# A change to a kernel

A Trainium2 kernel in Tile. Each change is traced through the code before it is run; then its result is given, and at the end why.

## The inputs

From the reference program:

~~~python
D_MODEL = 1024
BATCH = 1
SEQ = 512
DEPTH = 2
N_MIXERS = 2
ATTN_PAIRS = ((128, 1), (512, 4), (2048, 16))
N_ATTN_GROUPS = len(ATTN_PAIRS)
HEADS_PER_GROUP = 8
HEAD_DIM = D_MODEL // HEADS_PER_GROUP
ATTN_WIDTH = HEADS_PER_GROUP * HEAD_DIM
QKV_WIDTH = N_ATTN_GROUPS * 3 * ATTN_WIDTH
N_ALIBI_HEADS = N_ATTN_GROUPS * HEADS_PER_GROUP
Q_BLOCK = 128
POOL_WINDOWS = (2, 4, 8, 16)
POOL_GROUPS = len(POOL_WINDOWS)
POOL_GROUP_DIM = D_MODEL // POOL_GROUPS
D_FF = ((8 * D_MODEL + 3 * 256 - 1) // (3 * 256)) * 256
N_ATTN_LAYERS = (DEPTH + 1) // 2
N_POOL_LAYERS = DEPTH // 2
RMS_EPS = 1e-6
kernel_name = "dilated_attn_pool_hybrid_trunk"
_drawn_inputs = setup_inputs
def setup_inputs(seed: int = 0) -> dict:
    key = jax.random.key(seed)
    ks = jax.random.split(key, 13)
    f32 = jnp.float32
    nA, nP = N_ATTN_LAYERS, N_POOL_LAYERS
    return {
        "x": jax.random.normal(ks[0], (BATCH, SEQ, D_MODEL), f32),
        "attn_norm": 1.0 + 0.02 * jax.random.normal(ks[1], (nA, D_MODEL), f32),
        "w_qkv": jax.random.normal(ks[2], (nA, D_MODEL, QKV_WIDTH), f32) * D_MODEL ** -0.5,
        "w_attn_out": jax.random.normal(ks[3], (nA, ATTN_WIDTH, D_MODEL), f32) * ATTN_WIDTH ** -0.5,
        "pool_norm": 1.0 + 0.02 * jax.random.normal(ks[4], (nP, D_MODEL), f32),
        "w_pool_in": jax.random.normal(ks[5], (nP, D_MODEL, D_MODEL), f32) * D_MODEL ** -0.5,
        "w_pool_group": jax.random.normal(ks[6], (nP, POOL_GROUPS, POOL_GROUP_DIM, POOL_GROUP_DIM), f32) * POOL_GROUP_DIM ** -0.5,
        "pool_scale": 0.5 + 0.1 * jax.random.normal(ks[7], (nP, D_MODEL), f32),
        "ffn_norm": 1.0 + 0.02 * jax.random.normal(ks[8], (DEPTH, D_MODEL), f32),
        "w_ffn_gate_up": jax.random.normal(ks[9], (DEPTH, D_MODEL, 2 * D_FF), f32) * D_MODEL ** -0.5,
        "w_ffn_down": jax.random.normal(ks[10], (DEPTH, D_FF, D_MODEL), f32) * D_FF ** -0.5,
        "final_norm": 1.0 + 0.02 * jax.random.normal(ks[11], (D_MODEL,), f32),
    }
def setup_inputs(seed=0):
    import zlib
    import numpy as np
    out = dict(_drawn_inputs(seed))
    spreads = {}
    factors = {'attn_norm': 4.712, 'pool_norm': 7.691, 'ffn_norm': 2.917, 'final_norm': 2.83}
    for name, (base, spread) in spreads.items():
        noise = np.random.default_rng([zlib.crc32(name.encode()), seed]).standard_normal(out[name].shape)
        drawn = base * np.exp(spread * noise) if base else spread * noise
        out[name] = __import__('jax').numpy.asarray(drawn.astype(out[name].dtype))
    for name, factor in factors.items():
        out[name] = (out[name] * factor).astype(out[name].dtype)
    return out
~~~

## The kernel

This version passes the check below. Parts that the changes do not touch are left out, as marked.

~~~python
from collections import deque
from contextlib import ExitStack
import concourse.bass as bass
import concourse.tile as tile
from concourse import mybir
from concourse._compat import with_exitstack
F32 = mybir.dt.float32
F32R = mybir.dt.float32r
AF = mybir.ActivationFunctionType
OP = mybir.AluOpType
AX = mybir.AxisListType
PSUM = bass.MemoryType.PSUM
P = 128
S = 512
D = 1024
KC = D // P
HEADS = 8
DFF = 2816
FC = DFF // P
EPS = 1e-6
SCALE = 128 ** -0.5
NT = S // P
NI = P // NT
G = P + NI
Y16 = NT * NT
QUARTERS = ([(j, j * NI, P) for j in (3, 2, 1, 0)] + [(j, 0, j * NI) for j in (3, 2, 1)]
            + [(j, P, G) for j in (0, 3, 2, 1)])
FAR = 3.0e38
SLOPES = [2.0 ** (-8.0 * i / 24) for i in range(1, 25)]
WINDOWS = (2, 4, 8, 16)
PAD = 16
NORMS = 6
NF = 4
H2 = S // 2
K2 = KC // 2
NPLAIN = (2, 3)
WARM = 5
NOUT = 3
NSOLO = 2
PARTS = ((0, 2, False), (2, 10, True), (10, 18, True), (18, 22, False))
ENDS = 5
AHEAD = 2
BY_HAND = {mybir.EngineType.DVE, mybir.EngineType.Activation}
BACK = {"blocks": 3, "sums": 7}
BUFS = {"w": 5, "half": 2, "raw": 4, "rawhalf": 2}
COLS = {"w": D, "half": D // 2, "raw": D, "rawhalf": D // 2}
LINE = 64
APART = 28
NEAR = 9
OPEN = 4
FIXED = NEAR + OPEN
SLOTS = 15
def units_of(n):
    return (n,) if n <= KC else (n // 2, n - n // 2)
QK = [(0, 0), (0, 1), (1, 0), (1, 1), (2, 0), (2, 1)]
PIN_ORDER = (6, 7, 4, 5, 2, 3, 0, 1)
@with_exitstack
def trunk(ctx: ExitStack, tc: tile.TileContext, xT, xN, norms, w_first, w_qk, w_qkp, w_v0, w_v0p, w_v12, w_out, w_outp, w_pair, w_down, w_dblock, w_pin, w_pgrp,
          consts, ident_in, invcnt_in, outT, outR):
    nc = tc.nc
    cpool = ctx.enter_context(tc.tile_pool(name="cpool", bufs=1))
    wpool = ctx.enter_context(tc.tile_pool(name="wpool", bufs=1))
    tmp = ctx.enter_context(tc.tile_pool(name="tmp", bufs=2))
    psum = ctx.enter_context(tc.tile_pool(name="psum", bufs=8, space=PSUM))
    def x_tile(k, name="x", dtype=F32):
        return cpool.tile([P, S], dtype, tag=f"x{k}", name=name)
    X = [x_tile(k) for k in range(KC)]
    nrm = cpool.tile([P, NORMS, KC], F32, name="nrm")
    ident = cpool.tile([P, P], F32, name="ident")
    ones = cpool.tile([P, 1], F32, name="ones")
    nhalf = cpool.tile([P, NT], F32, name="nhalf")
    def ps():
        return psum.tile([P, S], F32, tag="ps", name="ps")
# ... lines 74 to 76 left out
    def split(hi, lo, v):
        nc.scalar.activation(hi, v, AF.Copy)
        nc.vector.tensor_tensor(lo, v, hi.bitcast(F32), op=OP.subtract)
    def split_neg(hi, lo, v):
        nc.scalar.activation(hi, v, AF.Copy, scale=-1.0)
        nc.vector.scalar_tensor_tensor(lo, v, -1.0, hi.bitcast(F32), op0=OP.mult, op1=OP.subtract)
    rings = {ring: [] for ring in BUFS}
    class Held:
        def __init__(self, ring, shift=0):
            self.live = True
            n = COLS[ring]
            if ring in ("w", "half"):
                t = wpool.tile([P, 2 * n + LINE], F32R, tag=ring, name=ring, bufs=BUFS[ring])
                self.t = [t[:, shift + i * n:shift + (i + 1) * n] for i in range(2)]
            else:
                self.t = wpool.tile([P, n], F32, tag=ring, name=ring, bufs=BUFS[ring])
            rings[ring].append(self)
        def done(self):
            self.live = False
    def free(ring, n=1):
        old = rings[ring]
        return all(not t.live for t in (old[len(old) - BUFS[ring] + i] for i in range(n) if len(old) + i >= BUFS[ring]))
    class Plain:
        def __init__(self, *srcs, shift=0, lean=False):
            self.srcs, self.n, self.w, self.shift, self.lean = srcs, sum(src.shape[-1] * (src.shape[1] if len(src.shape) == 3 else 1) for src in srcs), None, shift, lean
            loads.append((self, {"raw": 1}, self.load))
            steps.append((self, "w", self.split))
        def views(self, t):
            o = 0
            for src in self.srcs:
                q = src.shape[1] if len(src.shape) == 3 else 1
                v = t[:, o:o + q * src.shape[-1]]
                yield v.rearrange("p (q c) -> p q c", q=q) if len(src.shape) == 3 else v, src
                o += q * src.shape[-1]
        def load(self):
            self.raw = Held("raw")
            for v, src in self.views(self.raw.t):
                nc.sync.dma_start(v, src)
        def split(self):
            self.w = Held("w", self.shift)
            hi, lo = (t[:, :self.n] for t in self.w.t)
            if self.lean:
                nc.scalar.activation(hi, self.raw.t[:, :self.n], AF.Copy)
                nc.scalar.activation(lo, hi.bitcast(F32), AF.Copy, scale=-1.0)
                for v, src in self.views(lo):
                    nc.gpsimd.dma_start(v, src.bitcast(F32R), accum_op=OP.add)
            else:
                split(hi, lo, self.raw.t[:, :self.n])
            self.raw.done()
    class Pair:
        def __init__(self, src, shift, back):
            self.src, self.shift, self.back, self.w = src, shift, back, {}
            self.n = src.shape[-1] // 4
            loads.append((self, {"raw": 2, "rawhalf": 1}, self.load))
        def steps(self):
            return [(self, "w", self.blocks), (self, "w", self.sums), (self, "w", self.more), (self, "half", self.last)]
        def load(self):
            n = self.n
            self.a, self.b, self.c = (Held(r).t[:, :c * n] for r, c in (("raw", 2), ("raw", 2), ("rawhalf", 1)))
            self.held = rings["raw"][-2], rings["raw"][-1], rings["rawhalf"][-1]
            nc.sync.dma_start(self.b, self.src[:, :2 * n])
            nc.sync.dma_start(self.a, self.src[:, n:3 * n])
            nc.sync.dma_start(self.c, self.src[:, :n])
            nc.gpsimd.dma_start(self.b.rearrange("p (a c) -> p a c", a=2),
                                self.src[:, None, 3 * n:].to_broadcast([P, 2, n]), accum_op=OP.add)
        def take(self, name, ring, raw):
            self.w[name] = w = Held(ring, self.shift)
            w.n = self.n
            split(*(t[:, :raw.shape[-1]] for t in w.t), raw)
        def blocks(self):
            self.take("b", "w", self.a)
        def sums(self):
            self.take("s", "w", self.b)
        def more(self):
            a, b, n = self.a, self.b, self.n
            nc.vector.tensor_add(a[:, :n], a[:, :n], b[:, :n])
            nc.vector.tensor_add(a[:, n:], a[:, n:], a[:, :n])
            self.held[1].done()
            self.take("m", "w", a)
            self.held[0].done()
        def last(self):
            self.take("l", "half", self.c)
            self.held[2].done()
    loads, steps, units = deque(), deque(), deque()
    turn, hold, barred = [0], [False], set()
    def pump(n=1, must=False):
        turn[0] += not must
        for i in range(n):
            while loads and all(free(r, c) for r, c in loads[0][1].items()):
                loads[0][0].issued = turn[0]
                loads.popleft()[2]()
            if not steps or not free(steps[0][1]) or ((hold[0] or steps[0][0] in barred) and not must):
                assert not must
                return
            unit, back = steps[0][0], BACK.get(steps[0][2].__name__)
            if not must and back and unit.back and turn[0] < unit.issued + back:
                return
            steps.popleft()[2]()
    def until(kind):
        done = False
        while not done:
            while loads and all(free(r, c) for r, c in loads[0][1].items()):
                loads[0][0].issued = turn[0]
                loads.popleft()[2]()
            assert free(steps[0][1]), (steps[0][1], [t.live for t in rings[steps[0][1]][-6:]], [x[2].__name__ for x in list(steps)[:8]], kind)
            f = steps.popleft()[2]
            done = f.__name__ == kind
            f()
    def pairs(*srcs, shift=LINE // 4, back=False):
        these = [Pair(src, shift, back) for src in srcs]
        for parts in zip(*(p.steps() for p in these)):
            steps.extend(parts)
        units.append((these,))
    def share(n, *srcs, shift=0, lean=False):
        unit = Plain(*srcs, shift=shift, lean=lean)
        each = unit.n // n
        units.extend([(unit, i * each, each, i == n - 1) for i in range(n)])
    def plain_gu(layer, j):
        src = w_pair[layer, j]
        share(1, src[:, S:3 * S], lean=True)
        share(1, src[:, 3 * S:], src[:, :S], lean=True)
    def plain(*srcs, lean=False):
        for src in srcs:
            share(1, src, lean=lean)
    for h in range(HEADS):
# ... lines 202 to 208 left out
        if h == 0:
            plain(w_v0[0], w_v0[1])
        elif h % 2 == 0:
            pairs(w_v0p[h // 2 - 1])
        else:
            pairs(w_v12[h // 2, 0], w_v12[h // 2, 1], shift=APART)
    plain(*[w_out[m] for m in range(NOUT)])
    pairs(w_outp[0], back=True)
    pairs(w_outp[1], back=True)
    plain(w_out[NOUT])
    def ffn_plan(layer):
        j = 0
        for i, (first, end, block) in enumerate(PARTS):
            while j < (end + block if first else NPLAIN[layer] + AHEAD):
                if j < NPLAIN[layer]:
                    plain_gu(layer, j)
                else:
                    pairs(w_pair[layer, j], shift=0, back=True)
                if j == NPLAIN[layer]:
                    barred.add(steps[-6 if layer == 0 else -1][0])
                    for q, n in ((steps, 4), (loads, 1)):
                        two = [q.pop() for i in range(n)][::-1]
                        one = q.pop()
                        q.extend([*two[:n // 2], one, *two[n // 2:]] if n > 1 else [*two, one])
                j += 1
            if block:
                for m in range(K2):
                    pairs(w_dblock[sum(p[2] for p in PARTS) * layer + sum(p[2] for p in PARTS[:i]), m],
                          shift=0, back=True)
            else:
                sizes = units_of(end - first)
                step = D // (sizes[0] * P) if len(sizes) == 1 else 1
                for m in range(0, KC, step):
                    o = first * P
                    for n in sizes:
                        share(step, w_down[layer, m:m + step, :, o:o + n * P].rearrange("q p c -> p q c"), lean=layer == 0 or first == 0,
                              shift=LINE // 4 * (layer == 1 and end == FC and m + step > KC - ENDS))
                        o += n * P
    ffn_plan(0)
    plain(*[w_pin[m] for m in PIN_ORDER], lean=True)
    ffn_plan(1)
    class Share:
        def __init__(self, held, o, n, last):
            self.t, self.whole, self.last = [t[:, o:o + n] for t in held.t], held, last
        def done(self):
            if self.last:
                self.whole.done()
    def weights():
        unit, *share = units.popleft()
        while unit.w is None:
            pump(must=True)
        return Share(unit.w, *share)
    class Product:
        def __init__(self, n, ins, w=None, keep=None):
            self.n, self.ins, self.done, self.p, self.w = n, ins, 0, ps(), w
            self.sizes, self.used = units_of(n), {}
            self.tiles, self.keep = keep or [], keep is not None
        def where(self, k):
            i = 0
            while k >= self.sizes[i]:
                k -= self.sizes[i]
                i += 1
            if i == len(self.tiles):
                self.tiles.append(weights())
            return self.tiles[i], k
        def add(self, ks, cols=slice(0, S), pos=None):
            for k in ks:
                if self.w:
                    w, c = self.w, k if pos is None else pos + k
                else:
                    held, c = self.where(k)
                    w = held.t
                    i = self.tiles.index(held)
                    self.used[i] = self.used.get(i, 0) + 1
                    if self.used[i] == self.sizes[i] and not self.keep:
                        held.done()
                s = slice(c * P, (c + 1) * P)
                mh, ml = self.ins(k)
                nc.tensor.matmul(self.p[:, cols], w[0][:, s], mh[:, cols], start=self.done == 0, stop=False)
                nc.tensor.matmul(self.p[:, cols], w[0][:, s], ml[:, cols], start=False, stop=False)
                self.done += 1
                nc.tensor.matmul(self.p[:, cols], w[1][:, s], mh[:, cols], start=False, stop=self.done == self.n)
            if not self.w:
                pump(2)
            return self
    room, taken = {}, {}
    def slot(name, dtype=F32R, apart=False, open=False, far=False):
        top, low = range(FIXED + SLOTS - 1, FIXED - 1, -1), range(FIXED, FIXED + SLOTS)
        near, loose = list(range(NEAR)), list(range(NEAR, FIXED))
        if "far" not in room:
            top = low = []
# ... lines 300 to 303 left out
        else:
            order = [*low, *near, *loose] if far else [*near, *low, *loose]
        i = next(i for i in order if i not in taken and (i in loose or taken.get(i + 1) is not False if apart else i in loose or not taken.get(i - 1)))
        if i in loose:
            taken[i] = None
            t = cpool.tile([P, 2 * S + LINE], dtype, tag=f"slot{i}", name=name, bufs=1)
# ... lines 310 to 314 left out
    room["near"] = cpool.tile([P, NEAR * 2 * S + LINE], F32R, name="near")
    held = {}
    def give(key):
        del taken[held.pop(key)]
    operand = {}
    def stream(layer):
        return lambda k: operand[layer, k]
    def product(layer):
        return Product(KC, stream(layer)).add(range(KC)).p
    acc = {}
    def squared(k):
        sq = tmp.tile([P, S], F32, name="sq", bufs=3)
        nc.scalar.activation(sq, X[k], AF.Square)
        return sq
    def summed_up(layer, sq):
        if layer in acc:
            nc.vector.tensor_add(sq, acc[layer], sq)
        acc[layer] = sq
    def square(layer, k):
        summed_up(layer, squared(k))
    def scaled(layer, k, hi, lo, on_dve=False):
        g = nrm[:, layer, k:k + 1]
        if on_dve:
            nc.vector.tensor_scalar(hi, X[k], g, None, op0=OP.mult)
        else:
            nc.scalar.activation(hi, X[k], AF.Copy, scale=g)
        nc.vector.scalar_tensor_tensor(lo, X[k], g, hi.bitcast(F32), op0=OP.mult, op1=OP.subtract)
        operand[layer, k] = hi, lo
    def noted(layer, k):
        held[layer, k], t = slot("h", open=layer == 2 and k == KC - 1)
        scaled(layer, k, t[:, 0], t[:, 1])
    def note(layer, k):
        if layer < 4:
            noted(layer, k)
        square(layer, k)
    def rstd(parts):
        nt = parts[0].shape[1] // P
# ... lines 352 to 357 left out
        v = tmp.tile([P, nt], F32, tag="var", name="var")
        nc.vector.tensor_scalar(v, pc[:, :nt], 1.0 / D, EPS, op0=OP.mult, op1=OP.add)
        r, n = tmp.tile([P, nt], F32, tag="rcol", name="rcol"), nt // 2
# ... lines 361 to 363 left out
    def spread(r):
        pr = ps()
        for t, c in enumerate(r):
            nc.tensor.matmul(pr[:, t * P:(t + 1) * P], c.to_broadcast([P, P]), ident,
                             start=True, stop=True)
        return pr
    def row_of(pr):
        row = tmp.tile([P, S], F32, name="row", bufs=1)
        nc.scalar.activation(row, pr, AF.Copy)
        return row
    def begin(n, layer, ks):
        return [Product(KC, stream(layer)).add(ks) for i in range(n)]
    def finish(lead, layer, now, behind, rest=()):
        for f, ks in now:
            f.add(ks)
        hold[0] = bool(behind)
        r = rstd([acc[layer]])
        for f, ks in behind:
            f.add(ks)
        if behind:
            until("blocks")
        else:
            lead += begin(1, layer, range(4))
            rest = [(lead[-1], range(4, KC))]
        row = row_of(spread(r))
        for f, ks in rest:
            f.add(ks)
        return row
    def both(t):
        return t.rearrange("p (a c) -> p a c", a=2)
    def by_block(t, a=slice(0, 2)):
        return t.rearrange("p (x y z) -> p y x z", y=Y16, z=2)[:, a.start * Y16 // 2:a.stop * Y16 // 2]
    def in_place(t, a=slice(0, 2)):
        return t[:, a.start * H2:a.stop * H2]
    def mult(dst, w, half, T, name, n=K2, on=False):
        for k in range(n):
            c = slice(half * w.n + k * P, half * w.n + (k + 1) * P)
            th, tl = T[name, k]
            nc.tensor.matmul(dst, w.t[0][:, c], th, start=k == 0 and not on, stop=False, skip_group_check=on)
            nc.tensor.matmul(dst, w.t[0][:, c], tl, start=False, stop=False, skip_group_check=on)
            nc.tensor.matmul(dst, w.t[1][:, c], th, start=False, stop=k == n - 1, skip_group_check=on)
    def part(unit, name):
        while name not in unit.w:
            pump(must=True)
        return unit.w[name]
    def seven(T, one, two, scratch, after={}, blocks=False):
        (unit,), = units.popleft()
        into, left, right = by_block if blocks else in_place, slice(0, 1), slice(1, 2)
        def again(v):
            return v.unsqueeze(1).to_broadcast([P, 2, H2])
        p1, p26, p45, p73 = ps(), ps(), ps(), ps()
        def behind(i):
            pump()
            for f in after.get(i, ()):
                f()
        w = part(unit, "b")
        mult(p1[:, :H2], w, 0, T, "11")
        first, sums = scratch("first"), scratch("sums")
        nc.scalar.copy(first[:, :H2], p1[:, :H2])
        behind(0)
        mult(p26[:, :H2], w, 1, T, "21")
        w.done()
        behind(1)
        w = part(unit, "s")
        mult(p45[:, H2:], w, 0, T, "1")
        behind(2)
        mult(p73[:, :H2], w, 1, T, "3")
        w.done()
        behind(3)
        w = part(unit, "m")
        mult(p26[:, H2:], w, 0, T, "2")
        nc.vector.tensor_add(into(one), p26, again(first[:, :H2]))
        behind(4)
        mult(p73[:, H2:], w, 1, T, "22")
        w.done()
        if blocks:
            for a in (left, right):
                nc.vector.tensor_add(in_place(sums, a), in_place(p73, a), into(one, right))
        else:
            nc.vector.tensor_add(sums, p73, again(one[:, H2:]))
        behind(5)
        w = part(unit, "l")
        mult(p45[:, :H2], w, 0, T, "4")
        w.done()
        nc.vector.tensor_sub(into(two), p45, again(sums[:, :H2]))
        nc.vector.tensor_sub(into(one, right), sums[:, H2:], p45[:, H2:])
        behind(6)
    def chained(T, one, two, scratch, n, inner=False, after={}):
        (unit,), = units.popleft()
        left, right = slice(0, H2), slice(H2, S)
        alpha, beta, gamma = (ps()[:, :H2] for i in range(3))
        ab, cd = scratch("first"), scratch("sums")
        a, b, c, d = ab[:, left], ab[:, right], cd[:, left], cd[:, right]
        def behind(i):
            pump()
            for f in after.get(i, ()):
                f()
        wb = part(unit, "b")
        mult(alpha, wb, 0, T, "11", n)
        nc.scalar.copy(a, alpha)
        behind(0)
        ws = part(unit, "s")
        mult(gamma, ws, 0, T, "1", n)
        nc.scalar.copy(d, gamma)
        behind(1)
        wm = part(unit, "m")
        mult(alpha, wm, 0, T, "2", n, on=True)
        nc.scalar.copy(b, alpha)
        behind(2)
        mult(beta, wb, 1, T, "21", n)
        wb.done()
        nc.vector.tensor_add(one[:, left], beta, a)
        behind(3)
        mult(alpha, ws, 1, T, "3", n, on=True)
        ws.done()
        nc.scalar.copy(c, alpha)
        nc.vector.tensor_sub(two[:, right], d, c)
        behind(4)
        mult(gamma, wm, 1, T, "22", n, on=True)
        wm.done()
        nc.vector.tensor_sub(one[:, right], b, gamma)
        behind(5)
        w = part(unit, "l")
        mult(alpha, w, 0, T, "4", n, on=True)
        w.done()
        if not inner:
            nc.scalar.activation(two[:, left], alpha, AF.Copy, scale=-1.0)
        behind(6)
        return alpha
    class Temp:
        def __init__(self):
            self.i, t = slot("temp", F32)
            self.t = t.rearrange("p e c -> p (e c)")
        def done(self):
            del taken[self.i]
    def normed(layer, k, row, h, t, chained=False):
        for i in range(2):
            c = k + i * K2
# ... lines 502 to 512 left out
    def halves_of(hi, lo):
        return [tuple(v[:, a * H2:(a + 1) * H2] for v in (hi, lo)) for a in range(2)]
    def in_a_row(t):
        return t.rearrange("p (y x z) -> p x y z", y=Y16, z=2)
    with tc.tile_pool(name="opool", bufs=1) as opool:
        early = [opool.tile([P, 2, S], F32R, tag=f"o{k}", name="early") for k in range(K2)]
        with tc.tile_pool(name="apool", bufs=1) as apool:
            const = apool.tile([P, 5 * P], F32, name="const")
            d0, d12, swap = const[:, :2 * G], (const[:, 2 * G:2 * G + P], const[:, 2 * G + P:3 * G]), const[:, 3 * G:3 * G + P]
            rows = {}
            QKV = {}
            A = {}
            def scaled_by(t, p, blocks):
                nc.vector.tensor_mul(by_block(t) if blocks else t, p, rows["row"])
            def evac(h, u, p):
                g, c = QK[u]
                t = apool.tile([P, S], F32, name=f"qk{g}{c}")
                scaled_by(t, p, g == 0)
                QKV[h, g, c] = t
            def values12(after={}):
                t = apool.tile([P, NT, 4 * P], F32, name="v12")
# ... lines 534 to 547 left out
                def done(name):
                    for u in unit:
                        u.w[name].done()
                def behind(i):
                    for f in after.get(i, ()):
                        f()
                def quarter(a, c):
                    return t[:, 2 * a:2 * a + 2, c * H2:(c + 1) * H2]
# ... lines 556 to 586 left out
            VT = []
            def turn_values(h):
                t = apool.tile([P, NT, 2 * P], F32, name="v0")
                for c in range(2):
                    p = ps()
                    for b in range(NT):
                        nc.tensor.transpose(blk(p, b), blk(VT[c], b), ident)
                    nc.scalar.copy(t[:, :, c * P:(c + 1) * P], p.rearrange("p (b d) -> p b d", b=NT))
                QKV[h // 2, 0, 2] = t
            def blk(t, b, n=1):
                return t[:, b * P:(b + n) * P]
            def scores0(h):
                q0, k0 = QKV[h, 0, 0], QKV[h, 0, 1]
                b0 = apool.tile([P, 2 * G], F32, name="b0")
                nc.gpsimd.tensor_scalar(b0, d0, -SLOPES[h], None, op0=OP.mult)
                b12 = apool.tile([P, G], F32, name="b12")
                for g, b in ((1, b12[:, :P]), (2, b12[:, P:])):
                    nc.gpsimd.tensor_scalar(b, d12[g - 1], -SLOPES[8 * g + h], None, op0=OP.mult)
                st = apool.tile([P, 2, 2, 2, NT], F32, name="st")
                nm = apool.tile([P, 2, NT], F32, name="nm")
                s0 = apool.tile([P, NT, G], F32, name="s0")
# ... lines 608 to 626 left out
            def scores12(h):
                b12, st, nm = A[h]["b12"], A[h]["st"], A[h]["nm"]
                s12 = apool.tile([P, NT, G], F32, name="s12")
# ... lines 630 to 647 left out
            def scatter(h):
                far = apool.tile([P, 2, 2 * NT, NT], F32, tag="b12", name="far")
                nc.vector.tensor_mul(far, A[h]["st"][:, 0, ::-1].rearrange("p a s b -> p a (s b)").unsqueeze(3)
                                     .to_broadcast([P, 2, 2 * NT, NT]), place[:, None, None].to_broadcast([P, 2, 2 * NT, NT]))
                A[h]["far"] = far.rearrange("p a s r -> p (a s) r")
            def merge(h):
                st, s0, s12, far = (A[h][name] for name in ("st", "s0", "s12", "far"))
                mx = apool.tile([P, 2, NT], F32, name="mx")
                ex = apool.tile([P, 2, 2, NT], F32, name="ex")
                dd = apool.tile([P, 2, 2, NT], F32, name="dd")
                co = apool.tile([P, 2, NT], F32, name="co")
# ... lines 659 to 676 left out
            def zero(t, n):
                nc.scalar.activation(t, ones.to_broadcast([P, n]), AF.Copy, scale=0.0)
            T0 = []
            def turn0(h):
                s0 = A[h]["s0"]
                if not T0:
                    T0.append(apool.tile([P, 2 * NT - 1, P], F32, name="t0"))
# ... lines 684 to 697 left out
            def turn12(h):
                s12 = A[h]["s12"]
                if not T12:
                    T12.append(apool.tile([P, 2, NT, P], F32, name="t12"))
# ... lines 702 to 713 left out
                def v0(b):
                    return blk(QKV[h // 2, 0, 2][:, b, :], h % 2)
# ... lines 716 to 729 left out
            late = [apool.tile([P, S], F32R, tag=tag, name="early") for tag in ("t0", "o0")]
            late12 = apool.tile([P, 2, S], F32R, tag="t12", name="early")
            latev = apool.tile([P, 4, S], F32R, tag="v12", name="early")
            U = ([(early[k][:, 0], early[k][:, 1]) for k in range(K2)]
# ... lines 734 to 736 left out
            class Room:
                def __init__(self):
                    self.t = apool.tile([P, 2 * S], F32, name="room")
# ... lines 740 to 759 left out
            def halve(h):
                if h < 3:
                    OP2[h] = tuple(apool.tile([P, S], F32R, tag=f"qk{h}{c}", name="oh") for c in range(2))
                else:
                    held["o", h], b = slot("oh", open=h in (3, 6))
                    OP2[h] = b[:, 0], b[:, 1]
                split(*OP2[h], o[h])
            def scratch(name):
                return apool.tile([P, S], F32, tag="scratch", name=name, bufs=3)
            nc.scalar.dma_start(nrm, norms)
            lead = [Product(KC, stream(0), w=(None, None)) for i in range(NF)]
            idle = apool.tile([P, H2], F32, tag="s0", name="idle")
# ... lines 772 to 802 left out
            rows["row"] = apool.tile([P, S], F32, tag="row", name="row")
            nc.scalar.activation(rows["row"], spread(rcol), AF.Copy)
            lead[-1].add(range(3, KC))
            def later(f, *a):
                return lambda: f(*a)
            def between(h, g):
                if g == 0:
                    return {1: [later(merge, h - 1)], 3: [later(turn_values, h - 1)] if h > 1 else []} if h % 2 else {
                        1: [later(output, h - 2)], 2: [later(merge, h - 1)]}
                if g == (2 if h == 1 else 1):
                    return {0: [later(turn0, h - 1)], 2 + h % 2: [later(turn12, h - 1)], 4: [later(scores0, h)]}
                return {} if h % 2 else {2: [later(output, h - 1)]}
            prepare(0)
            for u in range(NF):
# ... lines 817 to 821 left out
            place = apool.tile([P, NT], F32, name="place")
# ... lines 823 to 834 left out
            for h in range(1, HEADS):
                for g in range(3):
# ... lines 837 to 842 left out
                    else:
                        for c in range(2):
                            QKV[h, g, c] = apool.tile([P, S], F32, name=f"qk{g}{c}")
                        seven(T, QKV[h, g, 0], QKV[h, g, 1], scratch, between(h, g), g == 0)
                if h == 1:
                    O = [opool.tile([P, 2, S], F32, tag=f"o{k}", name="o") for k in range(K2)]
                    o.extend(O[h % K2][:, h // K2] for h in range(HEADS))
                if h % 2 == 0:
                    VT[:] = [apool.tile([P, S], F32, tag=tag, name="vt") for tag in ("row", "o0")]
                    seven(T, *VT, scratch, {3: [later(scores12, h)], 6: [later(scatter, h)]}, True)
                elif h < HEADS - 1:
                    QKV[h // 2, 12, 2] = values12({0: [later(scores12, h)], 4: [later(scatter, h)]})
                else:
                    QKV[h // 2, 12, 2] = values12({0: [later(scores12, h)], 1: [later(halve, 0), later(halve, 1)],
                                                   2: [later(scatter, h), later(halve, 2), later(halve, 3)],
                                                   3: [later(merge, h)],
                                                   4: [later(give, ("t", k, 0)) for k in range(2)]
                                                   + [later(halve, 4), later(halve, 5)]})
            for key in [key for key in held if key[0] in "ht"]:
                give(key)
# ... lines 863 to 866 left out
            def heads(h):
                return OP2[h]
# ... lines 869 to 872 left out
            turn12(last)
            lead.append(Product(HEADS, heads).add(range(last - 1)))
            output(last)
            halve(last)
            for f in lead:
                f.add([last - 1])
            lead.append(Product(HEADS, heads).add(range(last)))
            T2 = {}
            def summed(k):
                hq = O[k].rearrange("p a (b c) -> p a b c", b=2)
                t = apool.tile([P, 2 * S], F32, name="room")
# ... lines 884 to 889 left out
                if k == K2 - 1:
                    v = apool.tile([P, 4, S], F32R, tag="v12", name="oh")
                    b = (v[:, 0], v[:, 1]), (v[:, 2], v[:, 3])
                else:
# ... lines 894 to 896 left out
                    else:
                        v = tuple(apool.tile([P, S], F32R, tag=tag, name="oh") for tag in ("row", "o0"))
                    w = opool.tile([P, 2, S], F32R, tag=f"o{k}", name="oh")
# ... lines 900 to 904 left out
            for k in range(K2):
                summed(k)
            def grown(m, p):
                x = X[m].rearrange("p (q c r) -> p q c r", c=NT, r=NT)
                nc.vector.tensor_add(x, x, p.rearrange("p (r c q) -> p q c r", r=NT, c=NT))
            def residual(m, p):
                grown(m, p)
                note(1, m)
            for m in range(NOUT):
                residual(m, lead.pop(0).add([last]).p)
            for u in range(2):
                one, two = (apool.tile([P, S], F32, tag=tag, name="one") for tag in ("s0", "s12"))
                seven(T2, one, two, scratch)
                if u:
                    for k in range(2):
                        give(("s", k))
                    ordered = tc.manual_schedule(engines=BY_HAND)
                    ordered.__enter__()
                for c, p in enumerate((one, two)):
                    m = NOUT + 2 * u + c
                    grown(m, p)
                    if u == 0:
                        note(1, m)
            f = Product(HEADS, heads).add(range(HEADS))
            for key in [key for key in held if key[0] == "o"]:
                give(key)
            noted(1, KC - 3)
            summed_up(1, squared(KC - 3))
            noted(1, KC - 2)
            sq = squared(KC - 2)
            grown(KC - 1, f.p)
            summed_up(1, sq)
            summed_up(1, squared(KC - 1))
            noted(1, KC - 1)
    with tc.tile_pool(name="fpool", bufs=2) as fpool:
        room["far"] = fpool.tile([P, SLOTS * 2 * S + LINE // 2], F32R, tag="far", name="far", bufs=1)
        def ftile(name, n=S):
            return fpool.tile([P, PAD + S], F32, tag="f", name=name, bufs=6)[:, :n]
        act = {}
        def keep(j, up):
            held["a", j], t = slot("a")
            act[j] = t[:, 0], t[:, 1]
            split(*act[j], up)
        def ffn(layer, nxt, lead, row):
            op = nxt - 1
            def gu():
                return lead.pop(0).p
            def scaled_pair(j):
                gt, pu = gu(), gu()
                up = tmp.tile([P, S], F32, tag="sq", name="u", bufs=3) if j > 1 else ftile("up")
                nc.vector.tensor_mul(gt, gt, row)
                nc.vector.tensor_mul(up, pu, row)
                nc.scalar.activation(gt, gt, AF.Silu)
                return gt, up
            def gated(gt, up):
                nc.vector.tensor_mul(up, up, gt)
            T = {}
            def prepared(T):
                top, low = ([Temp() for p in range(2)] for i in range(2))
                quarters = [[t.t.rearrange("p (q b c) -> p q b c", q=2, b=2) for t in ts] for ts in (top, low)]
                def normed(i):
                    for k in range(K2):
                        c = k + i * K2
                        nc.vector.scalar_tensor_tensor((top, low)[i][k // 2].t[:, k % 2 * S:(k % 2 + 1) * S], X[c], nrm[:, op, c:c + 1], row,
                                                       op0=OP.mult, op1=OP.mult)
                def a(p, b):
                    return quarters[0][p][:, :, b]
                def d(p, b):
                    return quarters[1][p][:, :, b]
                def named(name, p, v, by=split):
                    held["t", name, p], t = slot("t", apart=True)
                    by(*(t[:, e].rearrange("p (q c) -> p q c", q=2) for e in range(2)), v)
                    for q in range(2):
                        T[name, 2 * p + q] = tuple(t[:, e, q * H2:(q + 1) * H2] for e in range(2))
                def each(f):
                    for p in range(2):
                        f(p)
                normed(0)
                each(lambda p: named("11", p, a(p, 0)))
                each(lambda p: nc.vector.tensor_sub(a(p, 0), a(p, 1), a(p, 0)))
                each(lambda p: named("1", p, a(p, 0)))
                yield
                normed(1)
                each(lambda p: nc.vector.tensor_sub(a(p, 0), a(p, 0), d(p, 1)))
                each(lambda p: named("2", p, a(p, 0)))
                yield
                each(lambda p: named("21", p, d(p, 0)))
                each(lambda p: nc.vector.tensor_sub(a(p, 1), d(p, 1), a(p, 1)))
                each(lambda p: named("3", p, a(p, 1)))
                yield
                each(lambda p: named("22", p, d(p, 1), split_neg))
                yield
                each(lambda p: nc.vector.scalar_tensor_tensor(d(p, 0), a(p, 0), -1.0, d(p, 0), op0=OP.mult, op1=OP.subtract))
                each(lambda p: named("4", p, d(p, 0)))
                for t in (*top, *low):
                    t.done()
                yield
            B, U, late, beginning = {}, {}, deque(), {}
            def place(name, i):
                held["d", name, i], b = slot("d" + name, apart=True)
                return halves_of(b[:, 0], b[:, 1])
            def operands(i, u):
                B["11", i], B["21", i] = place("b", i)
                B["1", i], B["2", i] = place("12", i)
                t = tmp.tile([P, S], F32, tag="row", name="t", bufs=1)
                split(*B["11", i], u[:, :H2])
                nc.vector.tensor_sub(t[:, :H2], u[:, H2:], u[:, :H2])
                split(*B["1", i], t[:, :H2])
                U["u"], U["t"] = u, t
            def operands_right(i, v):
                u, t = U["u"], U["t"]
                nc.vector.tensor_sub(t[:, H2:], t[:, :H2], v[:, H2:])
                split(*B["2", i], t[:, H2:])
                if i % 2 == 0:
                    U["n"] = place("n", i)
                B["22", i] = U["n"][i % 2]
                split_neg(*B["22", i], v[:, H2:])
                B["3", i], B["4", i] = place("34", i)
                nc.vector.tensor_sub(u[:, :H2], v[:, H2:], u[:, H2:])
                split(*B["3", i], u[:, :H2])
            def operands_left(i, v):
                u, t = U["u"], U["t"]
                split(*B["21", i], v[:, :H2])
                nc.vector.scalar_tensor_tensor(u[:, H2:], t[:, H2:], -1.0, v[:, :H2], op0=OP.mult, op1=OP.subtract)
                split(*B["4", i], u[:, H2:])
            def later(f, *a):
                return lambda: f(*a)
            def waiting():
                hooks = {}
                for i in (4, 5, 6):
                    if late:
                        hooks[i] = [late.popleft()]
                return hooks
            def strassen_pair(u, first=None, right=None):
                gt = ftile("gt")
                hooks = dict(beginning) or waiting()
                beginning.clear()
                if "keep" in U:
                    hooks.setdefault(1, []).append(later(keep, *U.pop("keep")))
                def act_right():
                    nc.scalar.activation(gt[:, H2:], gt[:, H2:], AF.Silu)
                    nc.vector.tensor_mul(u[:, H2:], u[:, H2:], gt[:, H2:])
                    right()
                if first:
                    hooks.setdefault(2, []).extend([later(give, ("t", name, p)) for name in "12" for p in range(2)] + [first])
                if right:
                    hooks.setdefault(3, []).append(lambda: nc.scalar.activation(gt[:, :H2], gt[:, :H2], AF.Silu))
                    hooks.setdefault(5, []).append(act_right)
                left = chained(T, gt, u, ftile, K2, inner=True, after=hooks)
                if not right:
# ... lines 1055 to 1057 left out
            def gate_up(j, ahead):
                first, block = next((p[0], p[2]) for p in PARTS if p[0] <= j < p[1])
                u = tmp.tile([P, S], F32, tag="sq", name="u", bufs=3) if block or ahead else ftile("up")
                i, odd = (j - first) // 2, j % 2
                if block and odd and j == FC - 1:
                    strassen_pair(u, later(operands, i, U["even"]), later(operands_right, i, u))
                else:
                    strassen_pair(u)
                if j == FC - 1:
                    for key in [key for key in held if key[0] == "t"]:
                        give(key)
                if ahead and not block:
                    U["later"] = j, u
                elif not block:
                    if plains <= j < FC - 1:
                        U["keep"] = j, u
                    else:
                        keep(j, u)
                elif not odd:
                    U["even"] = u
                elif j == FC - 1:
                    operands_left(i, u)
                else:
                    late.extend([later(operands, i, U["even"]), later(operands_right, i, u), later(operands_left, i, u)])
            def down(m, p, last):
                nc.vector.tensor_add(X[m], X[m], p)
                if last:
                    note(nxt, m)
            plains, stage, ready = NPLAIN[layer], prepared(T), []
            def upto(n):
                lead.extend(begin(n - len(lead), op, range(KC)))
            next(stage)
            until("sums")
            upto(2 * plains - 1)
            next(stage)
            until("more")
            next(stage)
            until("last")
            upto(2 * plains)
            next(stage)
            for k in range(KC):
                give((op, k))
            def scaled_next():
                ready.append(scaled_pair(len(ready)))
            def kept():
                for j, (gt, up) in enumerate(ready):
                    gated(gt, up)
                    if j < 2:
                        keep(j, up)
                    else:
                        U["even"] = up
            def free_again():
                hold[0] = False
            j = plains
            beginning.update({0: [lambda: next(stage)], 1: [scaled_next], 2: [scaled_next], 3: [later(until, "blocks")],
                              4: [scaled_next] * (plains - 2), 5: [kept, later(until, "sums")], 6: [free_again]})
            for first, end, block in PARTS:
                while j < (end + block if first else plains + AHEAD):
                    gate_up(j, block and j == end)
                    if j == plains + 1:
                        ordered.__exit__(None, None, None)
                    j += 1
                last = end == FC
                if not block:
                    hidden, n = (lambda k: act[first + k]), end - first
                    early = [Product(n, hidden).add(range(n - 1)) for i in range(2)]
                if block:
                    D = dict(B)
                    for m in range(0, KC, 2):
                        one, two = ftile("one"), ftile("two")
                        chained(D, one, two, ftile, (end - first) // 2, after=waiting())
                        for q, v in ((m, one), (m + 1, two)):
                            if last and m < KC - 2:
                                late.append(later(down, q, v, last))
                            else:
                                down(q, v, last)
                    for key in [key for key in held if key[0] == "d"]:
                        give(key)
                    if "later" in U:
                        keep(*U.pop("later"))
                    continue
                for m in range(KC - ENDS if nxt == 4 and last else KC):
                    if early:
                        f = early.pop(0).add([n - 1])
                    else:
                        f = Product(n, hidden).add(range(n))
# ... lines 1144 to 1152 left out
        invcnt = fpool.tile([P, PAD], F32, name="invcnt", bufs=1)
# ... lines 1154 to 1165 left out
        Y = {}
        def pool(g, inside=None):
            Y[g] = []
            for c in range(2):
                if inside and c:
                    inside()
                left = KC - 2 * len(Y) - c + 2
                lead.extend(begin(min(left, 3) - len(lead), 2, range(KC)))
                p = lead.pop(0).p
                u = ftile("u", PAD + S)
                nc.vector.memset(u[:, :PAD], 0.0)
# ... lines 1177 to 1188 left out
                mean = tmp.tile([P, PAD], F32, name="mean")
# ... lines 1190 to 1194 left out
                held["y", g, c], t = slot("y", far=True)
                Y[g].append((t[:, 0], t[:, 1]))
                split(*Y[g][-1], y)
        M = {}
        def mixed(g):
            M[g] = [Product(2, lambda k: Y[g][k], w=wg[g // 2, g % 2]).add(range(2), pos=2 * c) for c in range(2)]
        def mix(g):
            if g not in M:
                mixed(g)
            for c, f in enumerate(M.pop(g)):
                m = 2 * g + c
                nc.vector.scalar_tensor_tensor(X[m], f.p, nrm[:, 5, m:m + 1], X[m],
# ... lines 1207 to 1210 left out
            for c in range(2):
                square(3, 2 * g + c)
                give(("y", g, c))
            for c in range(2):
# ... lines 1215 to 1219 left out
        mix(3)
        pool(1, lambda: mixed(2))
        mix(2)
        pool(0)
# ... lines 1224 to 1236 left out
        def end(i, half, js, f=None):
            if i not in ends:
                ends[i] = [weights() for n in units_of(HALF)]
            f = f or Product(HALF, hidden, keep=ends[i])
            return f.add(js, cols=halves[half])
        def add(i, half, f):
            m, cols = KC - ENDS + i, halves[half]
            nc.vector.tensor_add(X[m][:, cols], X[m][:, cols], f.p[:, cols])
            sq = ftile("sq", H2)
            nc.scalar.activation(sq, X[m][:, cols], AF.Square)
            return sq
        def emit(half, r):
            pr = spread(r)
            def out(ks):
                for k in ks:
                    y = X[k][:, halves[half]]
                    nc.vector.scalar_tensor_tensor(y, y, nrm[:, 4, k:k + 1], pr[:, :H2], op0=OP.mult, op1=OP.mult)
                    nc.sync.dma_start(outT[k], y)
            return out
        scaled_last, turned = {}, {}
        ends_room = fpool.tile([P, 4, 2, S], F32, tag="far", name="ends", bufs=1)
        def scale_last(k, on_dve=False):
            if k % NT == 0:
                scaled_last["t"] = ends_room[:, k // NT].rearrange("p e (a c) -> p (e a) c", a=2)
            y, x, g = scaled_last["t"][:, k % NT], X[k][:, halves[1]], nrm[:, 4, k:k + 1]
            if on_dve:
                nc.vector.tensor_scalar(y, x, g, None, op0=OP.mult)
            else:
                nc.scalar.activation(y, x, AF.Copy, scale=g)
            scaled_last[k] = y
        def turn_last(ks):
            for k in ks:
                for t in range(H2 // P):
                    if k % NT == 0:
                        turned[k // NT, t] = ps()
                    nc.tensor.transpose(turned[k // NT, t][:, k % NT * P:(k % NT + 1) * P],
                                        scaled_last[k][:, t * P:(t + 1) * P], ident)
        def total(t, sq):
            new = ftile("total", H2)
            nc.vector.tensor_add(new, t, sq)
            return new
# ... lines 1278 to 1299 left out
        sq = add(4, 1, f)
# ... lines 1301 to 1313 left out
def kernel(**inputs):
# ... lines 1315 to 1318 left out
    def tiled(w):
        k, m = w.shape[-2] // P, w.shape[-1] // P
        lead = w.shape[:-2]
        w = w.reshape(*lead, k, P, m, P)
        n = len(lead)
        return w.transpose(*range(n), n + 2, n + 1, n, n + 3).reshape(*lead, m, P, k * P)
# ... lines 1325 to 1327 left out
    def corners(w):
        return np.stack([w[..., 1, :, 1, :], w[..., 0, :, 0, :], w[..., 0, :, 1, :], w[..., 1, :, 0, :]], -2).reshape(
            *w.shape[:-4], P, 2 * D)
# ... lines 1331 to 1355 left out
    arrays = {
# ... lines 1357 to 1372 left out
        "consts": np.concatenate([main, first, np.where(d4 >= 0, 4.0 * d4, FAR),
                                  np.tile(np.where(d4 >= 0, 4.0 * d4, FAR)[:NI, :NI], (NT, 1)),
# ... lines 1375 to 1382 left out
    aps = {n: nc.dram_tensor(n, a.shape, F32, kind="ExternalInput").ap() for n, a in arrays.items()}
    out = nc.dram_tensor("out", (2, D * H2), F32, kind="ExternalOutput").ap()
# ... lines 1385 to 1391 left out
~~~

## The check

Each version is built for the chip and then run in the instruction-level simulator with its race detector on. The run must end, and the outputs must be finite and agree with the reference within bounds. A version can fail by a data race, a semaphore race, a deadlock, NaN or inf, wrong values, a read of memory that it has not written, or a refusal by the build. The simulator fills memory that was never written with NaN and refuses most reads of bytes that still belong to an earlier tile. Tile gives a tile its slot at its first write; tiles of one tag take their slots in the order in which the code first writes them, while other ready work may be reordered; a deadlock over slots is found when the kernel is built.

## Change 1, to the kernel above

~~~diff
--- before.py
+++ after.py
@@ -158,7 +158,7 @@
             self.take("l", "half", self.c)
             self.held[2].done()
     loads, steps, units = deque(), deque(), deque()
-    turn, hold, barred = [0], [False], set()
+    turn, hold, barred = [0], [False], []
     def pump(n=1, must=False):
         turn[0] += not must
         for i in range(n):
@@ -172,15 +172,15 @@
             if not must and back and unit.back and turn[0] < unit.issued + back:
                 return
             steps.popleft()[2]()
-    def until(kind):
+    def until(what):
         done = False
         while not done:
             while loads and all(free(r, c) for r, c in loads[0][1].items()):
                 loads[0][0].issued = turn[0]
                 loads.popleft()[2]()
-            assert free(steps[0][1]), (steps[0][1], [t.live for t in rings[steps[0][1]][-6:]], [x[2].__name__ for x in list(steps)[:8]], kind)
-            f = steps.popleft()[2]
-            done = f.__name__ == kind
+            assert free(steps[0][1]), (steps[0][1], [t.live for t in rings[steps[0][1]][-6:]], [x[2].__name__ for x in list(steps)[:8]], what)
+            unit, ring, f = steps.popleft()
+            done = what in (f.__name__, unit)
             f()
     def pairs(*srcs, shift=LINE // 4, back=False):
         these = [Pair(src, shift, back) for src in srcs]
@@ -224,12 +224,8 @@
                     plain_gu(layer, j)
                 else:
                     pairs(w_pair[layer, j], shift=0, back=True)
-                if j == NPLAIN[layer]:
-                    barred.add(steps[-6 if layer == 0 else -1][0])
-                    for q, n in ((steps, 4), (loads, 1)):
-                        two = [q.pop() for i in range(n)][::-1]
-                        one = q.pop()
-                        q.extend([*two[:n // 2], one, *two[n // 2:]] if n > 1 else [*two, one])
+                if j == NPLAIN[layer] - 1:
+                    barred.append(steps[-1][0])
                 j += 1
             if block:
                 for m in range(K2):
@@ -381,7 +377,9 @@
         for f, ks in behind:
             f.add(ks)
         if behind:
-            until("blocks")
+            until(barred[layer // 2])
+            if layer == 1:
+                until("blocks")
         else:
             lead += begin(1, layer, range(4))
             rest = [(lead[-1], range(4, KC))]
@@ -925,17 +923,16 @@
                     grown(m, p)
                     if u == 0:
                         note(1, m)
+                    else:
+                        square(1, m)
             f = Product(HEADS, heads).add(range(HEADS))
             for key in [key for key in held if key[0] == "o"]:
                 give(key)
+            grown(KC - 1, f.p)
             noted(1, KC - 3)
-            summed_up(1, squared(KC - 3))
-            noted(1, KC - 2)
-            sq = squared(KC - 2)
-            grown(KC - 1, f.p)
-            summed_up(1, sq)
-            summed_up(1, squared(KC - 1))
-            noted(1, KC - 1)
+            square(1, KC - 1)
+            for k in (KC - 2, KC - 1):
+                noted(1, k)
     with tc.tile_pool(name="fpool", bufs=2) as fpool:
         room["far"] = fpool.tile([P, SLOTS * 2 * S + LINE // 2], F32R, tag="far", name="far", bufs=1)
         def ftile(name, n=S):
@@ -1087,6 +1084,7 @@
             def upto(n):
                 lead.extend(begin(n - len(lead), op, range(KC)))
             next(stage)
+            upto(2 * plains - 2)
             until("sums")
             upto(2 * plains - 1)
             next(stage)
@@ -1094,6 +1092,7 @@
             next(stage)
             until("last")
             upto(2 * plains)
+            until("blocks")
             next(stage)
             for k in range(KC):
                 give((op, k))
@@ -1109,8 +1108,8 @@
             def free_again():
                 hold[0] = False
             j = plains
-            beginning.update({0: [lambda: next(stage)], 1: [scaled_next], 2: [scaled_next], 3: [later(until, "blocks")],
-                              4: [scaled_next] * (plains - 2), 5: [kept, later(until, "sums")], 6: [free_again]})
+            beginning.update({0: [lambda: next(stage)], 1: [later(until, "sums")], 3: [scaled_next, later(until, "more")],
+                              4: [scaled_next] * (plains - 1), 5: [kept], 6: [free_again]})
             for first, end, block in PARTS:
                 while j < (end + block if first else plains + AHEAD):
                     gate_up(j, block and j == end)
~~~

### Trace

1. Hunks in order.
 - `barred` becomes a list.
 - `until` accepts a step name or a unit.
 - `ffn_plan` drops the swap in `steps` and `loads` and bars the last plain gate/up unit (`j == NPLAIN[layer] - 1`).
 - `finish` runs `until(barred[layer // 2])`, plus `until("blocks")` when `layer == 1`.
 - The attention tail squares X[5], X[6] inside the `u` loop and moves `grown(KC - 1, ...)` before the `noted` calls (tags `sq`, slots `h`).
 - `ffn` gains `upto(2 * plains - 2)` and an `until("blocks")`.
 - `beginning` moves every `scaled_next` from hooks 1, 2 and 4 to hooks 3 and 4 (tags `ps`, `f`, `sq`), and the next pair's sums and more steps to hooks 1 and 3.

2. Names in `until` and `barred`. `what in (f.__name__, unit)` compares a string or an object by identity, since Plain and Pair define no equality. `finish` is called with layer 1 or 3 when `behind` is set, as far as `ffn`'s `op = nxt - 1` shows, giving barred[0] and barred[1]. Each `ffn_plan` appends once, at j = 1 and j = 2. `steps[-1][0]` there is the second Plain of `plain_gu`, the weights of product 4 (layer 0) or 6 (layer 1). Was that step possibly popped before `until`? `pump` refuses it unless `must`, and before the change that unit came after "sums", so a product needing it that early would have broken `until("sums")`. Closed as far as the printed lines go; the calls of `finish` are left out.

3. The `w` ring (5 slots), layer 0. The order is now p1 p2 p3 p4 b s m b2 s2 m2.
 - `finish` brings in up to p4, then b; b needs the slot of w_out[3], already done by `f`.
 - s needs p1 done: the leads complete by the end of `finish`.
 - m needs p2, and b2 needs p3, done by `upto(3)`.
 - s2 at hook 1 needs p4, done by `upto(4)`.
 - m2 at hook 3 needs b, done by `wb.done()` after the beta product and before `behind(3)`.
 No assertion in `until` fires.

4. The same ring, layer 1: p1..p6 b s m b2 s2 m2. p6 is the sixth and needs p1 done; before the change b was sixth and needed exactly that at the same place. b and s need p2 and p3, which `upto(4)` completes. m needs p4, b2 needs p5 after `upto(5)`, s2 needs p6 after `upto(6)`, and m2 needs b. Raw slots: the pair takes two of four, freed by the plain splits ahead of it in order. Closed.

5. The attention tail. m = 3 + 2u + c gives 5 and 6 for u = 1, so `square(1, 5)` and `square(1, 6)` follow their own `grown`. `grown(KC - 1, f.p)` precedes `square(1, KC - 1)` and `noted(1, KC - 1)`. Every k enters `acc[1]` once. `sq` has three buffers, with at most the running sum and one new square live. The `h` slots of these `noted` calls are still taken after the "o" keys are given back. Operands stay SBUF/PSUM on DVE and ACT. Closed.

6. Now the hooks and PSUM. The pool is `psum` with `bufs=8`, tag `ps`, each tile [128, 512] fp32 = 2048 bytes, one bank; the Trainium skill's PSUM page gives 8 banks of 2 KiB per partition, so there is no ninth. `upto(2 * plains)` leaves `lead` at 4 products in layer 0 and 6 in layer 1, all unread: only `scaled_pair` pops them through `gu()`. Then the first `strassen_pair` calls `chained`, which asks for three more: `alpha, beta, gamma = (ps()[:, :H2] for i in range(3))`.

7. Layer 0: 4 + 3 = 7 tiles. The spread and rstd tiles have been evacuated into `row` and `var`. It fits wherever `scaled_next` stands.

8. Layer 1, by hand:
 - `mult(alpha, wb, 0, T, "11", n)` takes the seventh bank.
 - `behind(0)` runs only `next(stage)`.
 - `mult(gamma, ws, 0, ...)` takes the eighth.
 - `behind(1)` runs only `until("sums")`, which touches no PSUM.
 - `mult(alpha, wm, 0, ..., on=True)` reuses alpha; `behind(2)` has no `scaled_next` now.
 - `mult(beta, wb, 1, T, "21", n)` is the first write of beta, a ninth tile.
 It needs one of the eight released. Alpha and gamma are used until later products ("3", "22", "4"), and the six leads have no reader yet in code order.
 In the passing code hook 1 had `scaled_next`: `nc.vector.tensor_mul(up, pu, row)` read the second lead before beta, which released one bank. That release is what has moved.

9. Can the scheduler pull a `scaled_pair` of hook 3 in front of beta? After beta comes `nc.vector.tensor_add(one[:, left], beta, a)`, and only then `behind(3)`. `one` is `gt = ftile("gt")`, tag `f`, whose first write is that add. The first two `scaled_pair` calls (`j` = 0 and 1) write `up = ftile("up")`, also tag `f`, later in the code. Tiles of one tag are first written in code order, so `up` cannot be written before `gt`, `gt` waits for beta, and beta waits for a bank that only the read of `pu` into `up` releases. The gate bank does not help: `gated` reads it at hook 5, after the Silu in place. So those two pairs close a cycle: beta matmul -> release of `pu` -> write of `up` -> write of `gt` -> beta.

10. Is there an escape through the third pair? `scaled_pair(2)` writes a `tmp` tile of tag `sq`, not `f`. It sits at hook 4, behind the add from beta on DVE. `ordered = tc.manual_schedule(engines=BY_HAND)` keeps DVE and ACT in written order until `j == plains + 1`. That exit is executed in `ffn` for layer 1 too, so the order must be entered again before it, in lines left out. With DVE in written order the add of beta stands before every `tensor_mul` that would read a lead, so this pair cannot release a bank either. Without that hand order this escape would be conceivable; the exit in layer 1 points the other way.

11. Remaining hooks. `kept` at 5 follows all three `scaled_next` calls in layer 1 (1 at hook 3, 2 at hook 4) and both in layer 0. `free_again` at 6 is unchanged. Layer 0's `f` tiles are first, sums, gt and two ups: five of six. No further fault.

12. Weighing. Names, weight rings, raw loads and the square sums hold. The fault met first is in the second FFN: six unread lead banks plus alpha and gamma fill PSUM, and beta's first write needs a release that comes only after beta's own consumer. Nothing wrong would be written; the slot cycle should be found while the kernel is built. The forecast is a deadlock. The remaining doubt is the unseen re-entry of the hand order.

Verdict before the run: it deadlocks (chance of passing: 7 in 100).

### Result

The version deadlocked.

~~~text
DeadlockException: Deadlock detected!
Tile raw_10973 (needed by I-10975, InstDMACopy from kernel.py::137) is waiting for a slot of tag 'raw' (without tag= or offset=, a tile's tag is its name) of pool 'wpool' (bufs=4); all of that tag's slots are held by raw_10711, raw_10712, raw_10842, raw_10844.
Tile rawhalf_11094 (needed by I-11097, InstDMACopy from kernel.py::139) is waiting for a slot of tag 'rawhalf' (without tag= or offset=, a tile's tag is its name) of pool 'wpool' (bufs=2); all of that tag's slots are held by rawhalf_10713, rawhalf_10974.
Tile ps_10884 (needed by I-10936, InstMatmult from kernel.py::400) is waiting for a slot of tag 'ps' (without tag= or offset=, a tile's tag is its name) of pool 'psum' (bufs=8); all of that tag's slots are held by ps_10599, ps_10612, ps_10736, ps_10761, ps_10792, ps_10849, ps_10883, ps_10885.
If the tiles on a line above must be live at the same time, raise bufs= for their tag or give some of them another tag.
  line 1384, in kernel: with tile.TileContext(nc) as tc:
~~~

## Trying a fix

Step 8 holds: `ps_10884` is beta; six unread leads plus alpha and gamma, `ps_10883` and `ps_10885`, hold all eight banks. The waits of `raw_10973` and `rawhalf_11094` stand behind the stalled pair. One lead must be read at hook 2, in layer 1 only.

~~~diff
--- before.py
+++ after.py
@@ -1109,6 +1109,6 @@
                 hold[0] = False
             j = plains
-            beginning.update({0: [lambda: next(stage)], 1: [later(until, "sums")], 3: [scaled_next, later(until, "more")],
-                              4: [scaled_next] * (plains - 1), 5: [kept], 6: [free_again]})
+            beginning.update({0: [lambda: next(stage)], 1: [later(until, "sums")], 2: [scaled_next] * (plains - 2),
+                              3: [scaled_next, later(until, "more")], 4: [scaled_next], 5: [kept], 6: [free_again]})
             for first, end, block in PARTS:
                 while j < (end + block if first else plains + AHEAD):
~~~

With `plains` 3, hook 2 reads `pu` into `up` before beta, so five lead banks and three products make eight. Layer 0 keeps its hooks and seven banks. The count of calls stays two and three. Tag `f` then first writes first, sums, up, gt, up: five of six. The third `up` remains at hook 4 in tag `sq`. The remaining risk is a fault that this deadlock hid, in the earlier loads or the left-out lines. Chance of passing: 87 in 100.

The patched version passed the check.

The run confirms that one `scaled_next` before beta cures the deadlock; the patched version was not run on a chip. It does not separate the change's other hunks. "One lead must be read at hook 2" is too strict: hook 0 or 1 also precedes beta, and the call reads two leads and frees one bank. The patch takes back one part of the change: in layer 1 one scaled pair is no longer delayed past beta.

## Why change 1 failed

A tile of tag `ps` gets its bank at its first write, and first writes within tag `f` follow code order. A read of a lead into an `up` of tag `f` that stands behind `gt` therefore cannot free the bank that `gt` itself waits for through beta. The rule comes from the stated check and the code's `bufs=8`. The kernel before the change was protected by its `scaled_next` calls at hooks 1 and 2, ahead of beta and of `gt`.

On a chip. The build stops while the instructions are being ordered, so no program exists and nothing reaches a chip.

The trace in hindsight. Steps 8 and 9 decided the case and hold. Step 10 rested on an unseen re-entry of `manual_schedule` for layer 1; the result shows that the third pair offered no escape, but not whether the hand order was the reason. Step 2 also left the calls of `finish` unseen; the patched version passed with them as they are. The `raw` and `rawhalf` waits were not forecast, though step 3 had put m2 at hook 3. They went away with a patch that touches only `scaled_next`, which fits a knock-on of the bank cycle.

To carry over. When evacuations of finished PSUM products are moved later among hooks, count unread products plus each new accumulator at its first write against `bufs`, and check whether anything keeps the evacuation behind that accumulator, such as a destination that shares a tag with an earlier tile whose first write needs the accumulator, or an engine order set by hand.
